# A change to a kernel

A Trainium2 kernel in Tile. Each change is traced through the code before it is run; then its result is given, and at the end why.

## The inputs

From the reference program:

~~~python
D_MODEL = 1024
BATCH = 1
SEQ = 2048
DEPTH = 1
DEC_BATCH = 8
DEC_SEQ = 8
PAST_LEN = 1024
PAGE_SIZE = 128
MIX_WIDTH = D_MODEL
SB_HEADS = 8
SB_HEAD_DIM = (MIX_WIDTH // 2) // SB_HEADS
SB_WIDTH = SB_HEADS * SB_HEAD_DIM
SB_BLOCK = 128
SB_BIAS_HI = -5.0
SB_BIAS_LO = -9.0
DN_HEADS = 4
DN_HEAD_DIM = (MIX_WIDTH - SB_WIDTH) // DN_HEADS
DN_WIDTH = DN_HEADS * DN_HEAD_DIM
DN_CONV = 4
DN_CHUNK = 64
D_FF = 256 * ((8 * D_MODEL // 3 + 255) // 256)
FFN_CONV = 3
NORM_EPS = 1e-6
N_MOD = 6
IN_COLS = 3 * SB_WIDTH + 3 * DN_WIDTH + 2 * DN_HEADS + DN_WIDTH
kernel_name = 'hybrid_stickbreak_gdn_convffn_adaln_step'
~~~

The reference program's inputs, by name, type and shape:

~~~text
x_prompt: float32 [1, 2048, 1024]
x_sample: float32 [8, 8, 1024]
c_prompt: float32 [1, 1024]
c_sample: float32 [8, 1024]
cache_k: float32 [1, 80, 128, 8, 64]
cache_v: float32 [1, 80, 128, 8, 64]
page_table: int32 [8, 8]
state_delta: float32 [1, 8, 4, 128, 128]
state_dn_conv: float32 [1, 8, 3, 1536]
state_ffn_conv: float32 [1, 8, 2, 5632]
w_ada: float32 [1, 1024, 6144]
b_ada: float32 [1, 6144]
g_attn_norm: float32 [1, 1024]
w_in: float32 [1, 1024, 3592]
g_q: float32 [1, 64]
g_k: float32 [1, 64]
sb_bias: float32 [1, 8]
g_sb_out: float32 [1, 64]
w_dn_conv: float32 [1, 4, 1536]
a_log: float32 [1, 4]
dt_bias: float32 [1, 4]
g_dn_out: float32 [1, 128]
w_out: float32 [1, 1024, 1024]
g_ffn_norm: float32 [1, 1024]
w_up: float32 [1, 1024, 5632]
w_ffn_conv: float32 [1, 3, 5632]
w_down: float32 [1, 2816, 1024]
~~~

## The kernel

This version passes the check below. Parts that the changes do not touch are left out, as marked.

~~~python
from contextlib import ExitStack
import concourse.bass as bass
import concourse.tile as tile
from concourse import mybir
from concourse._compat import with_exitstack
from concourse.masks import make_identity
F32 = mybir.dt.float32
F32R = mybir.dt.float32r
I32 = mybir.dt.int32
AF = mybir.ActivationFunctionType
ALU = mybir.AluOpType
AX = mybir.AxisListType
PSUM = bass.MemoryType.PSUM
DRAM = bass.MemoryType.DRAM
D = 1024
KD = D // 128
NP = 2048
NB, NS = 8, 8
T = NP + NB * NS
NT = T // 128 + 1
H, HD = 8, 64
DH, DD = 4, 128
# ... lines 23 to 29 left out
def rows(t):
    return min(128, T - 128 * t)
def bc(ap, shape, dim):
    return ap.unsqueeze(dim).to_broadcast(shape)
# ... lines 34 to 42 left out
):
    nc = tc.nc
    dve, act, pool, pe, sp = nc.vector, nc.scalar, nc.gpsimd, nc.tensor, nc.sync
    xs = [x_prompt[0][128 * t:128 * t + 128, :] for t in range(16)]
# ... lines 47 to 70 left out
    ident = ctile([128, 128], "ident")
# ... lines 72 to 74 left out
    def select(out, in_, pattern, op, fill, base, cm):
        pool.affine_select(out=out, in_=in_, pattern=pattern, compare_op=op,
                           fill=fill, base=base, channel_multiplier=cm)
    def tri(name, n=128, blk=None, cond=None, on=1.0, off=0.0, pl=const):
        m = pl.tile([n, n], F32, name=name)
# ... lines 80 to 85 left out
            select(v, v, [[blk, n // blk], [0, blk]], ALU.is_ge, off, blk - 1, -1)
        return m
    GE, GT = ALU.is_ge, ALU.is_gt
    P_GT_F = (1, -1, 0, GT)
    F_GE_P = (-1, 1, 0, GE)
# ... lines 91 to 114 stand in the diff
    B1 = ctile([128, KD, 9], "B1")
    A2 = ctile([128, KD, 9], "A2")
    B2 = ctile([128, KD, 9], "B2")
    cT = ctile([128, KD, 32], "cT")
    mod12 = ctile([128, 2, 512], "mod12")
    ba = ctile([128, NT, 8], "ba")
    dve.memset(ba, 0.0)
    beta, Gc, eg, neg, es, egl, cc, sk, ssq_q = (
        ctile([128, NT, DH], n) for n in ("beta", "Gc", "eg", "neg", "es", "egl", "cc", "sk", "ssq_q"))
    mhalf = ctile([128, 4], "mhalf")
    pool.memset(mhalf, -0.5)
    egs = ctile([128, NB, DH], "egs")
# ... lines 127 to 132 left out
    def rsqrt(pl, x, n, scale, name):
        k = x.shape[1]
        s = pl.tile([128, 16], F32, name=name + "_s", tag="rsq_s", bufs=4)
        act.activation(s[:n, :k], x, AF.Sqrt, bias=epst[:n], scale=scale)
        r = pl.tile([128, 16], F32, name=name + "_r", tag="rsq_r", bufs=4)
        dve.reciprocal(r[:n, :k], s[:n, :k])
        return r
    def rsqrt_pow(pl, x, n, k, scale, name):
        m = pl.tile([128, 4], F32, name=name + "_m", tag="rsl_m", bufs=3)
        dve.tensor_scalar(out=m[:n, :k], in0=x, scalar1=scale, scalar2=EPS, op0=ALU.mult, op1=ALU.add)
        r = pl.tile([128, 4], F32, name=name + "_r", tag="rsl_r", bufs=3)
# ... lines 144 to 161 stand in the diff
        dve.tensor_tensor(out=md, in0=mp, in1=bada, op=ALU.add)
# ... lines 163 to 169 stand in the diff
                src = tp[:, 32 * c:32 * c + 9]
                if dst is B1 or dst is B2:
                    dve.tensor_copy(dst[:, k, :], src)
                else:
# ... lines 174 to 227 stand in the diff
            for a, b in ((lh, rh), (lh, rl), (ll, rh)):
                pe.matmul(out, lhsT=a(k), rhs=b(k), start=(i == 0), stop=(i == 3 * nk - 1))
                i += 1
    def split_rows(pl, src, nk, n, tag, bufs, rb):
        out = []
        for k in range(nk):
            raw = pl.tile([128, n], F32, name=tag + "r", tag=tag + "r", bufs=rb)
            sp.dma_start(out=raw, in_=src[128 * k:128 * k + 128, :])
            w = pl.tile([128, 2, n], F32R, name=tag, tag=tag, bufs=bufs)
            act.copy(w[:, 0, :], raw)
            dve.tensor_tensor(out=w[:, 1, :], in0=raw, in1=w[:, 0, :], op=ALU.subtract)
            out.append(w)
# ... lines 240 to 275 stand in the diff
            sp.dma_start(out=cdr[0:4, :], in_=w_dn_conv[0][:, cs_])
            sp.dma_start(out=cdr[4:28, :], in_=state_dn_conv[0].rearrange("b i c -> (b i) c")[:, cs_])
            tp = ps1.tile([128, 512], F32, name="tpd", tag="tp", bufs=1)
            for c in range(4):
                pe.transpose(tp[:, 28 * c:28 * c + 28], cdr[:, 128 * c:128 * c + 128], ident[:28, :28])
            dve.tensor_copy(cwd[:, 4 * g:4 * g + 4, :], tp[:, :112].rearrange("p (c r) -> p c r", r=28))
        cst_d = p1a.tile([128, 12, 27], F32, name="cst_d")
        for c2 in range(6):
            w = split_rows(p1, W[:, 1536 + 256 * c2:1792 + 256 * c2], KD, 256, "w", 10, 3)
            for ci in range(2):
# ... lines 286 to 318 stand in the diff
            tp = ps1.tile([128, 512], F32, name="tpo", tag="tp", bufs=1)
            for i in range(4):
                pe.transpose(tp[:27, 128 * i:128 * i + 128], cst_d[:, 4 * c + i, :], ident)
            so = p1a.tile([27, 512], F32, name="so", tag="so", bufs=1)
            act.copy(so, tp[:27, :])
# ... lines 324 to 326 left out
    with tc.tile_pool(name="p1b", bufs=1, side="right", reuse_waits="tile") as p1b:
        ones = p1b.tile([128, 128], F32, name="ones")
        pool.memset(ones, 1.0)
        pen2 = {128: tri("pen2", cond=[F_GE_P], on=0.0, off=-BIG, pl=p1b),
# ... lines 331 to 343 left out
        act.activation(na, na, AF.Ln, bias=1.0)
# ... lines 345 to 358 left out
        for r, c0, c1 in ((128, 0, 16), (64, 16, 17)):
# ... lines 360 to 430 left out
        def ev_qk(g_b, isk, o):
            def f(t, r, ps):
                sq = p1b.tile([128, 256], F32, name="sq", tag="sq", bufs=1)
                act.activation(sq[:r], ps[:r, :256], AF.Square)
                ss = p1b.tile([128, 4], F32, name="ss", tag="ss", bufs=2)
                dve.tensor_reduce(out=ss[:r], in_=sq[:r].rearrange("p (h d) -> p h d", d=HD), axis=AX.X, op=ALU.add)
                rr, _ = rsqrt_pow(p1b, ss[:r], r, 4, 1.0 / HD, "qk")
# ... lines 438 to 458 left out
        def block_inverse(n, load, n_p, store):
# ... lines 460 to 465 left out
            for i in range(1, n):
                pr = p1b.tile([128, 1024], F32, name="pr", tag="pr", bufs=1)[:, :i * i].rearrange("p (a b) -> p a b", b=i)
# ... lines 468 to 472 left out
        def inverse_half(half):
            def load(Ns):
                for tt in range(8):
                    for h in range(DH):
                        p_ = 16 * tt + 4 * h
                        v = sp_s[8 * half + tt, 0:32, 0, 128 * h:128 * h + 32]
                        src = bass.AP(v.tensor, v.offset, [[32 * 2048 + 32, 4], [2048, 32], [1, 32]])
# ... lines 480 to 486 left out
        def inverse_sample():
            def load8(Ns):
                for h in range(DH):
                    v = sp_s[16, 0:8, 0, 128 * h:128 * h + 8]
                    src = bass.AP(v.tensor, v.offset, [[8 * 2048 + 8, 8], [2048, 8], [1, 8]])
# ... lines 492 to 495 left out
        def side():
# ... lines 497 to 511 left out
        todo, slot = side(), [0]
        def extra(t):
            slot[0] += 1
            if slot[0] % 3 == 0:
                next(todo, None)
        for c0, ev in ((1024, ev_v(0)), (1280, ev_v(256)), (512, ev_qk(gk_b, True, 0)), (768, ev_qk(gk_b, True, 256)),
                       (0, ev_qk(gq_b, False, 0)), (256, ev_qk(gq_b, False, 256))):
            tok_chunk(c0, 256, ev, extra)
        for _ in todo:
            pass
    p1.release()
    ps1.release()
    hpool.release()
    at_p = tc.alloc_tile_pool(name="at", bufs=1, side="left", reuse_waits="tile")
    ps3 = tc.alloc_tile_pool(name="atps", bufs=1, space=PSUM, reuse_waits="tile")
    ps2 = tc.alloc_tile_pool(name="dlps", bufs=1, space=PSUM, reuse_waits="tile")
# ... lines 528 to 542 stand in the diff
            for kind, n in ((1, r), (2, 128), (3, 128)):
# ... lines 544 to 550 stand in the diff
            for b in range(4):
                sl = slice(32 * b, 32 * b + 32)
# ... lines 553 to 559 stand in the diff
                for h in range(DH):
                    pe.matmul(qp[f2, h, 0:32], lhsT=Nm[f1, h, f2], rhs=Dm[f1, h, f1], start=True, stop=True,
                              tile_position=(a, a + 32))
                act.copy(rt[f2, :, 0:32], qp[f2, :, 0:32])
            ff = dtile("ff")
            for a in (0, 64):
                f1, f2 = slice(a, a + 32), slice(a + 32, a + 64)
                for h in range(DH):
                    pe.matmul(ff[f1, h, 0:32], lhsT=rt[f2, h, 0:32], rhs=Fm[f2, h, f2], start=True, stop=True,
                              tile_position=(a + 32, a))
                    if a == 0:
                        pe.matmul(ff[f2, h, 0:32], lhsT=Fm[f2, h, f2], rhs=rt[f2, h, 0:32], start=True, stop=True,
                                  tile_position=(a + 32, a + 32))
                dve.tensor_tensor(out=Fm[f1, :, f2], in0=Fm[f1, :, f2], in1=ff[f1, :, 0:32], op=ALU.subtract)
# ... lines 574 to 580 stand in the diff
                          tile_position=(0, 64))
            act.copy(rt2[hi], qp[hi, :, 0:64])
            ff = dtile("ff2")
            for h in range(DH):
                pe.matmul(ff[lo, h, 0:64], lhsT=rt2[hi, h, :], rhs=Fm[hi, h, hi], start=True, stop=True,
                          tile_position=(64, 0))
            dve.tensor_tensor(out=Fm[lo, :, hi], in0=Fm[lo, :, hi], in1=ff[lo, :, 0:64], op=ALU.subtract)
        else:
            Fm = FD[:, 0]
            fsv = fs_s.rearrange("(h b) j i -> b j h i", h=DH)
            for b in range(NB):
# ... lines 592 to 604 left out
                S0 = p2.tile([128, NB, 128], F32, name="S0", tag="S0", bufs=1)
# ... lines 606 to 625 left out
        if t < 16:
# ... lines 627 to 629 left out
            for h in range(DH):
                dve.scalar_tensor_tensor(out=S[:, h, :], in0=S[:, h, :], scalar=egl[:, t, h:h + 1],
                                         in1=sn[:, h, :], op0=ALU.mult, op1=ALU.add)
# ... lines 633 to 635 left out
        for h in range(DH):
            pe.matmul(op[:r, h, :], lhsT=it[:r, h, :r], rhs=vn[:r, h, :], start=True, stop=True)
        dve.tensor_tensor(out=oq[:r], in0=oq[:r], in1=op[:r], op=ALU.add)
        sp.dma_start(out=om_s[tsl, 512:1024], in_=oq[:r].rearrange("p h c -> p (h c)"))
        if t == 16:
# ... lines 641 to 647 stand in the diff
                    sn = dtile("sns")
                    for b in range(4):
                        pe.matmul(sn[:, b, :], lhsT=km[:, 4 * b4 + b, :], rhs=vn[:64, h, :], start=True, stop=True)
                    for b in range(4):
                        j = 4 * b4 + b
                        dve.scalar_tensor_tensor(out=S0[:, j, :], in0=S0[:, j, :], scalar=egs[:, j, h:h + 1],
                                                 in1=sn[:, b, :], op0=ALU.mult, op1=ALU.add)
# ... lines 655 to 660 stand in the diff
                v = at_p.tile([128, 4, 128], F32, name="v", tag="v", bufs=6)
                sp.dma_start(out=v, in_=vp2[gs, 128 * p:128 * p + 128].rearrange("(t p) c -> p t c", p=128))
                VS[g] = v
                QS = []
                for e in range(2):
                    h = 2 * p + e
                    for x, nm in ((0, "kh"), (1, "kl")):
                        t_ = at_p.tile([128, 512], F32R, name=nm, tag=nm, bufs=9)
# ... lines 669 to 671 left out
                    q = at_p.tile([128, 512], F32R, name="q", tag="q", bufs=4)
# ... lines 673 to 677 left out
                for c in range(g, -1, -1):
                    diag = c == g
                    aT = {}
                    for e in range(2):
                        h = 2 * p + e
                        halves = []
                        for i2 in range(2):
                            sg = at_p.tile([128, 2, 512], F32, name="sg", tag="sg", bufs=5)
                            P = at_p.tile([128, 2, 513], F32, name="P", tag="P", bufs=6)
# ... lines 687 to 713 left out
                            last[e, i2] = P
                            halves.append(sg)
                        for kb in range(4):
                            i0 = kb if diag else 0
                            tp = ps3.tile([128, 512], F32, name="tpa", tag="tp", bufs=2)
# ... lines 719 to 725 stand in the diff
                        c0 = 128 * kb if diag else 0
                        for e in range(2):
# ... lines 728 to 733 stand in the diff
                for i in range(4):
                    pe.transpose(tp[:, 128 * i:128 * i + 128], of[:, 128 * i:128 * i + 128], ident)
# ... lines 736 to 744 stand in the diff
        mr = p4.tile([8, 128], F32, name="mr")
        pool.memset(mr, 1.0)
        v = mr.rearrange("p (a b) -> p a b", b=8)
        select(v, v, [[0, 16], [1, 8]], GT, 0.0, 0, -1)
        mh = p4.tile([2, 128], F32, name="mh")
# ... lines 750 to 753 left out
        tp = dtile("tpsm")
        pe.transpose(tp[:, 0, :8], mr, ident[:8, :8])
        pe.transpose(tp[:, 0, 8:10], mh, ident[:2, :2])
# ... lines 757 to 759 left out
        sp.dma_start(out=qsm, in_=qs_s)
        ksm = p4.tile([64, 512], F32, name="ksm")
        sp.dma_start(out=ksm, in_=ks2)
# ... lines 763 to 765 left out
        tp = dtile("tps").rearrange("p a (b c) -> p a b c", b=2)
        for p in range(4):
            pe.transpose(tp[:, p, 0, :], qsm[:, 128 * p:128 * p + 128], ident[:64, :64])
            pe.transpose(tp[:, p, 1, :], ksm[:, 128 * p:128 * p + 128], ident[:64, :64])
# ... lines 770 to 773 left out
        oa = p4.tile([128, NB, HD], F32, name="oa")
        ck = cache_k[0].rearrange("n t h d -> n t (h d)")
        cv = cache_v[0].rearrange("n t h d -> n t (h d)")
        for b in range(NB):
            po = ps2.tile([128, 128], F32, name="pos", tag="d", bufs=3)
            vsm = p4.tile([8, 512], F32, name="vsm", tag="vsm", bufs=1)
# ... lines 780 to 785 stand in the diff
                    vpg = p4.tile([128, 4, 512], F32, name="vpg", tag="vpg", bufs=1)
                    for j in range(4):
                        i = b * NPAGE + 4 * c + j
                        dq_ = sp if b % 2 else pool
                        pg = dq_.value_load(pt[0:1, i:i + 1], min_val=0, max_val=PHYS - 1)
                        kpg = p4.tile([128, 512], F32, name="kpg", tag="kpg", bufs=2)
# ... lines 792 to 794 left out
                        for p in range(4):
                            pe.transpose(tp[:, p, :], kpg[:, 128 * p:128 * p + 128], ident)
                        (act.copy if j % 2 else dve.tensor_copy)(kTb[:, :, 128 * j:128 * j + 128], tp)
                z = ps2.tile([128, 512], F32, name="zs", tag="d", bufs=3)
                for p in range(4):
                    rhs = kTb[:, p, :] if c < 2 else kn[:, p, 8 * b:8 * b + 8]
                    pe.matmul(z[32 * p:32 * p + 32, :n], lhsT=qbd[:, p, b, :], rhs=rhs, start=True, stop=True,
                              tile_position=(0, 32 * p))
# ... lines 803 to 806 left out
                P = p4.tile([128, 513], F32, name="Ps", tag="Ps", bufs=2)
# ... lines 808 to 815 left out
                prev = P
                tp = dtile("tpt")
                aT = p4.tile([128, 4, 128], F32, name="aTs", tag="aTs", bufs=1)
# ... lines 819 to 821 left out
                else:
                    for j in range(4):
                        pe.transpose(tp[:, j, :], sg[:, 128 * j:128 * j + 128], ident)
                    act.copy(aT, tp)
                for j in range(1 if c == 2 else 4):
                    for p in range(4):
# ... lines 828 to 830 left out
                        pe.matmul(po[32 * p:32 * p + 32, :], lhsT=aT[:kk_, j, 32 * p:32 * p + 32], rhs=rhs,
                                  start=(c == 2), stop=(c == 0 and j == 3), tile_position=(0, 32 * p))
            dve.tensor_scalar(out=oa[:, b, :], in0=po[:, 0:64], scalar1=m0[:, 0:1], scalar2=None, op0=ALU.mult)
            dve.scalar_tensor_tensor(out=oa[:, b, :], in0=po[:, 64:128], scalar=m0[:, 1:2], in1=oa[:, b, :],
                                     op0=ALU.mult, op1=ALU.add)
# ... lines 836 to 845 stand in the diff
    def gate_rows(pl, ps, half, r, t):
        g = pl.tile([128, D], F32, name="gt", tag=f"gt{int(t == 16)}", bufs=1)
        for c in range(2):
            row0 = 32 * (c + (0 if half == 0 else 2))
            p_ = ps.tile([128, 512], F32, name="gtp", tag="mm", bufs=4)
            sel = pl.tile([128, 128], F32, name="gsel", tag="gsel", bufs=2)
            if t < 16:
                dve.tensor_copy(sel, ident[:, row0:row0 + 1].to_broadcast([128, 128]))
            else:
                dve.tensor_copy(sel[:, :64].rearrange("p (b t) -> p b t", t=8),
                                bc(ident[:, row0 + 1:row0 + 9], [128, 8, 8], 2))
# ... lines 857 to 866 stand in the diff
            om = p5.tile([128, D], F32, name="om", tag="om", bufs=2)
            sp.dma_start(out=om[:r], in_=om_s[sl, :])
            zg = p5.tile([128, 512], F32, name="zgt", tag="zgt", bufs=2)
            sp.dma_start(out=zg[:r], in_=zg_s[sl, :])
            x = p5.tile([128, D], F32, name="x", tag="x", bufs=3)
            sp.dma_start(out=x[:r], in_=xs[t])
            sq = p5.tile([128, D], F32, name="osq", tag="osq", bufs=2)
            act.activation(sq[:r], om[:r], AF.Square)
            ss = p5.tile([128, 12], F32, name="oss", tag="oss", bufs=2)
            dve.tensor_reduce(out=ss[:r, 0:8], in_=sq[:r, :512].rearrange("p (h d) -> p h d", d=HD), axis=AX.X, op=ALU.add)
            dve.tensor_reduce(out=ss[:r, 8:12], in_=sq[:r, 512:].rearrange("p (h d) -> p h d", d=DD), axis=AX.X, op=ALU.add)
            dve.tensor_scalar(out=ss[:r, 0:8], in0=ss[:r, 0:8], scalar1=1.0 / HD, scalar2=EPS, op0=ALU.mult, op1=ALU.add)
# ... lines 879 to 894 left out
            for c in range(2):
# ... lines 896 to 901 left out
                dve.tensor_tensor(out=ml_[:, 4 * c:4 * c + 4, :r], in0=m32[:, :, :r], in1=mh_[:, 4 * c:4 * c + 4, :r],
                                  op=ALU.subtract)
            return x, mh_, ml_
        def middle(t, x, mh_, ml_):
            r = rows(t)
            sl = slice(128 * t, 128 * t + r)
            g = gtp_ if t < 16 else gts_
            x1 = p5.tile([128, D], F32, name="x1", tag="x1", bufs=2)
            for c in range(2):
                cs_ = slice(512 * c, 512 * c + 512)
                ps = ps5.tile([128, 512], F32, name="omm", tag="mm", bufs=4)
# ... lines 913 to 919 stand in the diff
            r = rows(t)
            sl = slice(128 * t, 128 * t + r)
            sq2 = p5.tile([128, D], F32, name="sq2", tag="osq", bufs=2)
            s2 = p5.tile([128, 1], F32, name="s2", tag="s2", bufs=2)
            act.activation(sq2[:r], x1[:r], AF.Square, accum_out=s2[:r])
            r2 = rsqrt(p5, s2[:r], r, 1.0 / D, "n2")
            xn = p5.tile([128, D], F32, name="xn", tag="xn", bufs=2)
            act.activation(xn[:r], x1[:r], AF.Copy, scale=r2[:r, 0:1])
            h32 = p5.tile([128, KD, 128], F32, name="h32", tag="h32", bufs=2)
            for c in range(2):
# ... lines 930 to 932 left out
                if t < 16:
                    for k in range(4):
                        kk_ = 4 * c + k
                        act.activation(h32[:, kk_, :], tp[:, k, :], AF.Identity, bias=B2[:, kk_, 0:1],
                                       scale=A2[:, kk_, 0:1])
                else:
                    ks_ = slice(4 * c, 4 * c + 4)
                    v = h32[:, ks_, :r].rearrange("p k (b t) -> p k b t", t=NS)
                    dve.tensor_tensor(out=v, in0=tp[:, :, :r].rearrange("p k (b t) -> p k b t", t=NS),
                                      in1=bc(A2[:, ks_, 1:9], [128, 4, NB, NS], 3), op=ALU.mult)
                    dve.tensor_tensor(out=v, in0=v, in1=bc(B2[:, ks_, 1:9], [128, 4, NB, NS], 3), op=ALU.add)
            sp.dma_start(out=h2_s[:, sl].rearrange("(k p) t -> p k t", p=128), in_=h32[:, :, :r])
        f, m = {0: front(0)}, {}
        for t in range(NT + 1):
            if t + 1 < NT:
                f[t + 1] = front(t + 1)
            if t < NT:
# ... lines 950 to 955 stand in the diff
    with tc.tile_pool(name="p7", bufs=1, side="right", reuse_waits="tile") as p7, \
            tc.tile_pool(name="p7ps", bufs=1, space=PSUM, reuse_waits="tile") as ps7:
        def raw7(shape):
            t_ = p7.tile([128, 512], F32, name="raw", tag="raw", bufs=3)
            return t_
        def load_w(j):
            out = []
            wv = w_up[0].rearrange("(k p) (x f) -> p k x f", p=128, x=2)
            for k2 in range(4):
                raw = raw7(None).rearrange("p (k x f) -> p k x f", k=2, x=2)
                for kk_ in range(2):
                    sp.dma_start(out=raw[:, kk_], in_=wv[:, 2 * k2 + kk_, :, 128 * j:128 * j + 128])
# ... lines 968 to 973 left out
        for g, (b0, n) in enumerate(BLK):
            for k in range(KD):
                raw = raw7(None)
# ... lines 977 to 981 left out
        for g in range(11):
            cfr = raw7(None)
            cs_ = slice(512 * g, 512 * g + 512)
# ... lines 985 to 990 left out
        for j in range(NF):
# ... lines 992 to 994 left out
            prev = [None, None]
            for g, (b0, n) in enumerate(BLK):
                npr = min(n, NP - b0)
                res = []
                for i in range(2):
                    c = j + NF * i
                    ps = ps7.tile([128, 512], F32, name="up", tag="up", bufs=6)
                    mm3(ps[:, :n], lambda k: w[k // 2][:, 0, k % 2, i, :], lambda k: w[k // 2][:, 1, k % 2, i, :],
                        lambda k: h2h[g][:, k, :], lambda k: h2l[g][:, k, :], KD)
                    pre = p7.tile([128, 426], F32, name="fpre", tag=f"fpre{i}", bufs=2)
# ... lines 1005 to 1015 left out
                    if npr < n:
                        dve.tensor_copy(cst_f[:, c, 0:2], pre[:, npr:npr + 2])
                        pr = p7.tile([128, NB, 10], F32, name="fprs", tag="fprs", bufs=2)
# ... lines 1019 to 1039 left out
    with tc.tile_pool(name="p8", bufs=1, side="left", reuse_waits="tile") as p8, \
            tc.tile_pool(name="p8ps", bufs=1, space=PSUM, reuse_waits="tile") as ps8:
        gtp_, gts_ = gate_rows(p8, ps8, 1, 128, 0), gate_rows(p8, ps8, 1, 64, 16)
        for c in range(2):
            cs_ = slice(512 * c, 512 * c + 512)
            wds = split_rows(p8, w_down[0][:, cs_], NF, 512, "wd", 24, 4)
            for t in range(NT):
                r = rows(t)
                sl = slice(128 * t, 128 * t + r)
                at = p8.tile([128, NF, 128], F32, name="at", tag="at", bufs=2)
                sp.dma_start(out=at[:, :, :r], in_=act_s[:, sl].rearrange("(k p) t -> p k t", p=128))
                x1 = p8.tile([128, 512], F32, name="x1", tag="x1", bufs=2)
# ... lines 1052 to 1056 left out
                ps = ps8.tile([128, 512], F32, name="dmm", tag="mm", bufs=4)
# ... lines 1058 to 1074 left out
def kernel(**inputs):
    import numpy as _np
    import concourse.bacc as _bacc
    import concourse.tile as _tile
# ... lines 1079 to 1081 left out
    arrays, args = {}, []
    for name in _INS:
        a = _np.ascontiguousarray(inputs[name])
        arrays[f"in_{name}_dram"] = a
        args.append(nc.dram_tensor(f"in_{name}_dram", a.shape, _mybir.dt.from_np(a.dtype), kind="ExternalInput").ap())
# ... lines 1087 to 1093 stand in the diff
~~~

## The check

Each version is built for the chip and then run in the instruction-level simulator with its race detector on. The run must end, and the outputs must be finite and agree with the reference within bounds. A version can fail by a data race, a semaphore race, a deadlock, NaN or inf, wrong values, a read of memory that it has not written, or a refusal by the build. The simulator fills memory that was never written with NaN and refuses most reads of bytes that still belong to an earlier tile. Tile gives a tile its slot at its first write; tiles of one tag take their slots in the order in which the code first writes them, while other ready work may be reordered; a deadlock over slots is found when the kernel is built.

## Change 1, to the kernel above

~~~diff
--- before.py
+++ after.py
@@ -91,24 +91,24 @@
     mask01 = tri("mask01", cond=[P_GT_F])
     gq_b = ctile([128, 64], "gq_b")
     gk_b = ctile([128, 64], "gk_b")
-    sp.dma_start(out=gq_b, in_=g_q[0].partition_broadcast(128))
-    sp.dma_start(out=gk_b, in_=g_k[0].partition_broadcast(128))
+    pool.dma_start(out=gq_b, in_=g_q[0].partition_broadcast(128))
+    pool.dma_start(out=gk_b, in_=g_k[0].partition_broadcast(128))
     act.mul(gq_b, gq_b, HD ** -0.5)
     bias_b = ctile([128, H], "bias_b")
-    sp.dma_start(out=bias_b, in_=sb_bias[0].partition_broadcast(128))
+    pool.dma_start(out=bias_b, in_=sb_bias[0].partition_broadcast(128))
     alog_b = ctile([128, DH], "alog_b")
-    sp.dma_start(out=alog_b, in_=a_log[0].partition_broadcast(128))
+    pool.dma_start(out=alog_b, in_=a_log[0].partition_broadcast(128))
     dtb_b = ctile([128, DH], "dtb_b")
-    sp.dma_start(out=dtb_b, in_=dt_bias[0].partition_broadcast(128))
+    pool.dma_start(out=dtb_b, in_=dt_bias[0].partition_broadcast(128))
     brow = ctile([128, 1], "brow")
     dve.memset(brow, 0.0)
     for h in range(H):
         p0 = 32 * (h // 2) + 8 * (h % 2)
-        sp.dma_start(out=brow[p0:p0 + 8, :], in_=sb_bias[0, h:h + 1].partition_broadcast(8))
+        pool.dma_start(out=brow[p0:p0 + 8, :], in_=sb_bias[0, h:h + 1].partition_broadcast(8))
     gout = ctile([128, 2], "gout")
-    sp.dma_start(out=gout[0:64, 0:1], in_=g_sb_out[0].unsqueeze(1))
-    sp.dma_start(out=gout[64:128, 0:1], in_=g_sb_out[0].unsqueeze(1))
-    sp.dma_start(out=gout[:, 1:2], in_=g_dn_out[0].unsqueeze(1))
+    pool.dma_start(out=gout[0:64, 0:1], in_=g_sb_out[0].unsqueeze(1))
+    pool.dma_start(out=gout[64:128, 0:1], in_=g_sb_out[0].unsqueeze(1))
+    pool.dma_start(out=gout[:, 1:2], in_=g_dn_out[0].unsqueeze(1))
     gnT = ctile([128, 16], "gnT")
     cwd = ctile([128, 12, 28], "cwd")
     A1 = ctile([128, KD, 9], "A1")
@@ -144,18 +144,24 @@
         pool.tensor_tensor(out=r[:n, :k], in0=m[:n, :k], in1=mhalf[:n, :k], op=ALU.pow)
         return r, m
     hpool = tc.alloc_tile_pool(name="hT", bufs=1, side="left", reuse_waits="tile")
-    hh = [hpool.tile([128, KD, min(512, T - 512 * g)], F32R, name=f"hh{g}") for g in range(5)]
-    hl = [hpool.tile([128, KD, min(512, T - 512 * g)], F32R, name=f"hl{g}") for g in range(5)]
-    def mod_rows(pl, ps, j, md, bufs, tag, nb):
-        mp = ps.tile([128, 512], F32, name="mp", tag=tag, bufs=nb)
+    GT_ = [(0, 1, 2, 3), (4, 5, 6), (7, 8, 9), (10, 11, 12), (13, 14, 15, 16)]
+    GB = [(128 * ts[0], sum(rows(t) for t in ts)) for ts in GT_]
+    hh, hl = [], []
+    for g, (b0, n) in enumerate(GB):
+        hh.append(hpool.tile([128, KD, n], F32R, name=f"hh{g}"))
+        hl.append(hpool.tile([128, KD, n], F32R, name=f"hl{g}"))
+    def mod_rows(pl, ps, j, md, tag, bufs):
+        mp = ps.tile([128, 512], F32, name="mp", tag="d", bufs=3)
         for k in range(KD):
-            for c in range(4):
-                n = 4 * j + c
-                wt = pl.tile([128, 512], F32, name="wada", tag="wada", bufs=bufs)
-                sp.dma_start(out=wt, in_=w_ada[0][128 * k:128 * k + 128, 512 * n:512 * n + 512])
-                pe.matmul(mp[32 * c:32 * c + 32, :], lhsT=cT[:, k, :], rhs=wt,
-                          start=(k == 0), stop=(k == KD - 1), tile_position=(0, 32 * c))
-        bada = pl.tile([128, 512], F32, name="bada", tag="bada", bufs=1)
+            for c2 in range(2):
+                wt = pl.tile([128, 1024], F32, name="wada", tag=tag, bufs=bufs)
+                n = 2048 * j + 1024 * c2
+                sp.dma_start(out=wt, in_=w_ada[0][128 * k:128 * k + 128, n:n + 1024])
+                for c1 in range(2):
+                    c = 2 * c2 + c1
+                    pe.matmul(mp[32 * c:32 * c + 32, :], lhsT=cT[:, k, :], rhs=wt[:, 512 * c1:512 * c1 + 512],
+                              start=(k == 0), stop=(k == KD - 1), tile_position=(0, 32 * c))
+        bada = pl.tile([128, 1024], F32, name="bada", tag=tag, bufs=bufs)[:, :512]
         for c in range(4):
             n = 4 * j + c
             sp.dma_start(out=bada[32 * c:32 * c + 32], in_=b_ada[0, 512 * n:512 * n + 512].partition_broadcast(32))
@@ -163,7 +169,7 @@
         want = {0: [(0, B1, 0), (1, B1, 0), (2, A1, 2), (3, A1, 2)],
                 1: [(2, B2, 2), (3, B2, 2)], 2: [(0, A2, 0), (1, A2, 0)]}[j]
         for q in range(4):
-            tp = ps.tile([128, 512], F32, name="tpm", tag=tag, bufs=nb)
+            tp = ps.tile([128, 512], F32, name="tpm", tag="d", bufs=3)
             pe.transpose(tp[:, :128], md[:, 128 * q:128 * q + 128], ident)
             for c, dst, c0 in want:
                 k = 4 * (c - c0) + q
@@ -174,54 +180,8 @@
                     g0 = 0 if dst is A1 else 8
                     dve.tensor_scalar(out=dst[:, k, :], in0=src, scalar1=1.0, scalar2=gnT[:, g0 + k:g0 + k + 1],
                                       op0=ALU.add, op1=ALU.mult)
-    with tc.tile_pool(name="p0", bufs=1, side="right", reuse_waits="tile") as p0, \
-            tc.tile_pool(name="p0ps", bufs=2, space=PSUM) as ps0:
-        craw = p0.tile([9, D], F32, name="craw")
-        sp.dma_start(out=craw[0:1, :], in_=c_prompt)
-        sp.dma_start(out=craw[1:9, :], in_=c_sample)
-        gn = p0.tile([16, 128], F32, name="gn")
-        sp.dma_start(out=gn[0:8, :], in_=g_attn_norm[0].rearrange("(k p) -> k p", p=128))
-        sp.dma_start(out=gn[8:16, :], in_=g_ffn_norm[0].rearrange("(k p) -> k p", p=128))
-        act.activation(craw, craw, AF.Silu)
-        dve.memset(cT, 0.0)
-        tp = ps0.tile([128, 512], F32, name="tpc", tag="tp")
-        for k in range(KD):
-            pe.transpose(tp[:, 9 * k:9 * k + 9], craw[:, 128 * k:128 * k + 128], ident[:9, :9])
-        dve.tensor_copy(cT[:, :, 0:9], tp[:, :72].rearrange("p (k c) -> p k c", c=9))
-        tp = ps0.tile([128, 512], F32, name="tpg", tag="tp")
-        pe.transpose(tp[:, :16], gn, ident[:16, :16])
-        dve.tensor_copy(gnT, tp[:, :16])
-        md0 = p0.tile([128, 512], F32, name="md0")
-        mod_rows(p0, ps0, 0, md0, 8, "mp", 2)
-        for g in range(5):
-            ts = range(4 * g, min(4 * g + 4, NT))
-            xn = []
-            for t in ts:
-                n = rows(t)
-                x = p0.tile([128, D], F32, name="nx", tag="nx", bufs=6)
-                sp.dma_start(out=x[:n], in_=xs[t])
-                junk = p0.tile([128, D], F32, name="nj", tag="nj", bufs=1)
-                ss = p0.tile([128, 1], F32, name="nss", tag="nss", bufs=4)
-                act.activation(junk[:n], x[:n], AF.Square, accum_out=ss[:n])
-                r = rsqrt(p0, ss[:n], n, 1.0 / D, "nr")
-                dve.tensor_scalar(out=x[:n], in0=x[:n], scalar1=r[:n, 0:1], scalar2=None, op0=ALU.mult)
-                xn.append(x)
-            W = sum(rows(t) for t in ts)
-            for k in range(KD):
-                tp = ps0.tile([128, 512], F32, name="ntp", tag="ntp", bufs=3)
-                for i, t in enumerate(ts):
-                    n = rows(t)
-                    pe.transpose(tp[:, 128 * i:128 * i + n], xn[i][:n, 128 * k:128 * k + 128], ident[:n, :n])
-                h32 = p0.tile([128, 512], F32, name="h32", tag="h32", bufs=2)
-                if g < 4:
-                    act.activation(h32[:, :W], tp[:, :W], AF.Identity, bias=B1[:, k, 0:1], scale=A1[:, k, 0:1])
-                else:
-                    v = h32[:, :W].rearrange("p (b t) -> p b t", t=NS)
-                    dve.tensor_tensor(out=v, in0=tp[:, :W].rearrange("p (b t) -> p b t", t=NS),
-                                      in1=bc(A1[:, k, 1:9], [128, NB, NS], 2), op=ALU.mult)
-                    dve.tensor_tensor(out=v, in0=v, in1=bc(B1[:, k, 1:9], [128, NB, NS], 2), op=ALU.add)
-                dve.tensor_copy(hh[g][:, k, :], h32[:, :W])
-                dve.tensor_tensor(out=hl[g][:, k, :], in0=h32[:, :W], in1=hh[g][:, k, :], op=ALU.subtract)
+    p1 = tc.alloc_tile_pool(name="p1", bufs=1, side="right", reuse_waits="tile")
+    ps1 = tc.alloc_tile_pool(name="p1ps", bufs=1, space=PSUM, reuse_waits="tile")
     def mm3(out, lh, ll, rh, rl, nk):
         i = 0
         for k in range(nk):
@@ -240,36 +200,96 @@
         return out
     W = w_in[0]
     def htok(h, t):
-        r = rows(t)
-        return lambda k: h[t // 4][:, k, 128 * (t % 4):128 * (t % 4) + r]
-    FBLK = [(512 * g, min(512, T - 512 * g)) for g in range(5)]
-    p1 = tc.alloc_tile_pool(name="p1", bufs=1, side="right", reuse_waits="tile")
-    ps1 = tc.alloc_tile_pool(name="p1ps", bufs=1, space=PSUM, reuse_waits="tile")
-    def tok_chunk(c0, n, evac, extra=None):
-        w = split_rows(p1, W[:, c0:c0 + n], KD, 260, "w", 10, 3) if n == 260 else \
-            split_rows(p1, W[:, c0:c0 + n], KD, n, "w", 10, 3)
+        g = [i for i, ts in enumerate(GT_) if t in ts][0]
+        o = 128 * t - GB[g][0]
+        return lambda k: h[g][:, k, o:o + rows(t)]
+    def tok_chunk(c0, n, evac, extra=None, before=None):
+        w = split_rows(p1, W[:, c0:c0 + n], KD, n, "w", 10, 3)
         for t in range(NT):
+            if before is not None:
+                before(t)
             r = rows(t)
             ps = ps1.tile([128, 512], F32, name="tm", tag="mm", bufs=4)
             mm3(ps[:r, :n], htok(hh, t), htok(hl, t), lambda k: w[k][:, 0, :], lambda k: w[k][:, 1, :], KD)
             evac(t, r, ps)
             if extra is not None:
                 extra(t)
-    with tc.tile_pool(name="p1a", bufs=1, side="right", reuse_waits="tile") as p1a:
-        def ev_z(c):
+    with tc.tile_pool(name="p0", bufs=1, side="right", reuse_waits="tile") as p0:
+        def big(name):
+            return p0.tile([128, D], F32, name=name, tag="big", bufs=8)
+        craw = big("craw")
+        sp.dma_start(out=craw[0:1, :], in_=c_prompt)
+        sp.dma_start(out=craw[1:9, :], in_=c_sample)
+        def load_x(t):
+            x = big("nx")
+            sp.dma_start(out=x[:rows(t)], in_=xs[t])
+            return x
+        xg = {t: load_x(t) for t in range(4)}
+        gn = p0.tile([16, 128], F32, name="gn")
+        sp.dma_start(out=gn[0:8, :], in_=g_attn_norm[0].rearrange("(k p) -> k p", p=128))
+        sp.dma_start(out=gn[8:16, :], in_=g_ffn_norm[0].rearrange("(k p) -> k p", p=128))
+        act.activation(craw[:9], craw[:9], AF.Silu)
+        dve.memset(cT, 0.0)
+        tp = ps1.tile([128, 512], F32, name="tpc", tag="d", bufs=3)
+        for k in range(KD):
+            pe.transpose(tp[:, 9 * k:9 * k + 9], craw[:9, 128 * k:128 * k + 128], ident[:9, :9])
+        dve.tensor_copy(cT[:, :, 0:9], tp[:, :72].rearrange("p (k c) -> p k c", c=9))
+        tp = ps1.tile([128, 512], F32, name="tpg", tag="d", bufs=3)
+        pe.transpose(tp[:, :16], gn, ident[:16, :16])
+        dve.tensor_copy(gnT, tp[:, :16])
+        def norm_x(t):
+            n, x = rows(t), xg[t]
+            junk = big("nj")
+            ss = p0.tile([128, 1], F32, name="nss", tag="nss", bufs=4)
+            act.activation(junk[:n], x[:n], AF.Square, accum_out=ss[:n])
+            r, _ = rsqrt_pow(p0, ss[:n], n, 1, 1.0 / D, "nr")
+            dve.tensor_scalar(out=x[:n], in0=x[:n], scalar1=r[:n, 0:1], scalar2=None, op0=ALU.mult)
+        for t in range(4):
+            norm_x(t)
+        md0 = big("md0")[:, :512]
+        mod_rows(p0, ps1, 0, md0, "big", 8)
+        def make_h(g):
+            ts, W_ = GT_[g], GB[g][1]
+            for k in range(KD):
+                tp = ps1.tile([128, 512], F32, name="ntp", tag="d", bufs=3)
+                for i, t in enumerate(ts):
+                    n = rows(t)
+                    pe.transpose(tp[:, 128 * i:128 * i + n], xg[t][:n, 128 * k:128 * k + 128], ident[:n, :n])
+                h32 = p0.tile([128, 512], F32, name="h32", tag="h32", bufs=2)
+                w = min(W_, NP - GB[g][0])
+                act.activation(h32[:, :w], tp[:, :w], AF.Identity, bias=B1[:, k, 0:1], scale=A1[:, k, 0:1])
+                if w < W_:
+                    v = h32[:, w:W_].rearrange("p (b t) -> p b t", t=NS)
+                    dve.tensor_tensor(out=v, in0=tp[:, w:W_].rearrange("p (b t) -> p b t", t=NS),
+                                      in1=bc(A1[:, k, 1:9], [128, NB, NS], 2), op=ALU.mult)
+                    dve.tensor_tensor(out=v, in0=v, in1=bc(B1[:, k, 1:9], [128, NB, NS], 2), op=ALU.add)
+                dve.tensor_copy(hh[g][:, k, :], h32[:, :W_])
+                dve.tensor_tensor(out=hl[g][:, k, :], in0=h32[:, :W_], in1=hh[g][:, k, :], op=ALU.subtract)
+        def ev_z(pl, c):
             def f(t, r, ps):
                 o = 8 if c == 0 else 0
                 if c == 0:
                     dve.tensor_copy(ba[:r, t, :], ps[:r, 0:8])
-                y = p1a.tile([128, 260], F32, name="zg", tag="ev", bufs=3)
+                y = pl.tile([128, 260], F32, name="zg", tag="ev", bufs=2)
                 act.activation(y[:r, o:260], ps[:r, o:260], AF.Silu)
                 z0 = 260 * c + o - 8
                 sp.dma_start(out=zg_s[128 * t:128 * t + r, z0:z0 + 260 - o], in_=y[:r, o:260])
             return f
-        for c in (0, 1):
-            tok_chunk(3072 + 260 * c, 260, ev_z(c))
+        def next_group(t):
+            for g, ts in enumerate(GT_):
+                if t == ts[0]:
+                    if g:
+                        for u in ts:
+                            norm_x(u)
+                    make_h(g)
+                    if g < 4:
+                        for u in GT_[g + 1]:
+                            xg[u] = load_x(u)
+        tok_chunk(3072, 260, ev_z(p0, 0), before=next_group)
+    with tc.tile_pool(name="p1a", bufs=1, side="right", reuse_waits="tile") as p1a:
+        tok_chunk(3332, 260, ev_z(p1a, 1))
         for j in (1, 2):
-            mod_rows(p1a, ps1, j, mod12[:, j - 1, :], 6, "d", 3)
+            mod_rows(p1a, ps1, j, mod12[:, j - 1, :], "wada", 3)
         for g in range(3):
             cdr = p1a.tile([28, 512], F32, name="cdr", tag="cdr", bufs=1)
             cs_ = slice(512 * g, 512 * g + 512)
@@ -286,33 +306,32 @@
                 c = 2 * c2 + ci
                 fs = slice(128 * ci, 128 * ci + 128)
                 prev = None
-                for g, (b0, n) in enumerate(FBLK):
+                for g, (b0, n) in enumerate(GB):
+                    npr = min(n, NP - b0)
                     ps = ps1.tile([128, 512], F32, name="fm", tag="mm", bufs=4)
                     mm3(ps[:, :n], lambda k: w[k][:, 0, fs], lambda k: w[k][:, 1, fs],
                         lambda k: hh[g][:, k, :], lambda k: hl[g][:, k, :], KD)
                     out = p1a.tile([128, 512], F32, name="dno", tag="dno", bufs=2)
-                    if g < 4:
-                        pre = p1a.tile([128, 515], F32, name="pre", tag="pre", bufs=2)
-                        if prev is None:
-                            dve.memset(pre[:, 0:3], 0.0)
-                        else:
-                            dve.tensor_copy(pre[:, 0:3], prev[:, 512:515])
-                        act.copy(pre[:, 3:515], ps)
-                        prev = pre
-                        src = lambda i: pre[:, i:i + 512]
-                        dst = out
+                    pre = p1a.tile([128, 515], F32, name="pre", tag="pre", bufs=2)
+                    if prev is None:
+                        dve.memset(pre[:, 0:3], 0.0)
                     else:
-                        dve.tensor_copy(cst_d[:, c, 0:3], prev[:, 512:515])
+                        dve.tensor_copy(pre[:, 0:3], prev[0][:, prev[1]:prev[1] + 3])
+                    act.copy(pre[:, 3:3 + npr], ps[:, :npr])
+                    prev = (pre, npr)
+                    def conv(dst, src):
+                        dve.tensor_scalar(out=dst, in0=src(0), scalar1=cwd[:, c, 0:1], scalar2=None, op0=ALU.mult)
+                        for i in range(1, 4):
+                            dve.scalar_tensor_tensor(out=dst, in0=src(i), scalar=cwd[:, c, i:i + 1],
+                                                     in1=dst, op0=ALU.mult, op1=ALU.add)
+                    conv(out[:, :npr], lambda i: pre[:, i:i + npr])
+                    if npr < n:
+                        dve.tensor_copy(cst_d[:, c, 0:3], pre[:, npr:npr + 3])
                         pr = p1a.tile([128, NB, 11], F32, name="pres", tag="pres", bufs=2)
                         dve.tensor_copy(pr[:, :, 0:3], cwd[:, c, 4:28].rearrange("p (b i) -> p b i", i=3))
-                        act.copy(pr[:, :, 3:11], ps[:, :n].rearrange("p (b t) -> p b t", t=NS))
+                        act.copy(pr[:, :, 3:11], ps[:, npr:n].rearrange("p (b t) -> p b t", t=NS))
                         dve.tensor_copy(cst_d[:, c, 3:27].rearrange("p (b i) -> p b i", i=3), pr[:, :, 8:11])
-                        src = lambda i: pr[:, :, i:i + 8]
-                        dst = out[:, :n].rearrange("p (b t) -> p b t", t=NS)
-                    dve.tensor_scalar(out=dst, in0=src(0), scalar1=cwd[:, c, 0:1], scalar2=None, op0=ALU.mult)
-                    for i in range(1, 4):
-                        dve.scalar_tensor_tensor(out=dst, in0=src(i), scalar=cwd[:, c, i:i + 1],
-                                                 in1=dst, op0=ALU.mult, op1=ALU.add)
+                        conv(out[:, npr:n].rearrange("p (b t) -> p b t", t=NS), lambda i: pr[:, :, i:i + 8])
                     act.activation(out[:, :n], out[:, :n], AF.Silu)
                     sp.dma_start(out=dn_s[128 * c:128 * c + 128, b0:b0 + n], in_=out[:, :n])
         for c in range(3):
@@ -528,15 +547,16 @@
     def dtile(name):
         return ps2.tile([128, DH, 128], F32, name=name, tag="d", bufs=3)
     p2 = tc.alloc_tile_pool(name="p2", bufs=1, side="right", reuse_waits="tile")
+    p4 = tc.alloc_tile_pool(name="p4", bufs=1, side="right", reuse_waits="tile")
     S = p2.tile([128, DH, 128], F32, name="S")
     dve.memset(S, 0.0)
     def stage2(t):
         r = rows(t)
         tsl = slice(128 * t, 128 * t + r)
-        dT = p2.tile([128, 2, DH, 128], F32, name="dT", tag="dT", bufs=2)
+        dT = p2.tile([128, 2, DH, 128], F32, name="dT", tag="dT", bufs=1)
         sp.dma_start(out=dT[:, :, :, :r].rearrange("p a h t -> p (a h) t"),
                      in_=dn_s[0:1024, tsl].rearrange("(c p) t -> p c t", p=128))
-        s_ = p2.tile([128, 4, DH, 128], F32, name="s_", tag="s_", bufs=2)
+        s_ = p2.tile([128, 4, DH, 128], F32, name="s_", tag="s_", bufs=1)
         if r == 128:
             sp.dma_start(out=s_.rearrange("p k h c -> p k (h c)"), in_=sp_s[t])
         else:
@@ -544,7 +564,7 @@
                 sp.dma_start(out=s_[:r, kind, :, :n],
                              in_=sp_s[t, :r, kind, :].rearrange("p (h c) -> p h c", h=DH)[:, :, :n])
         Nm, it, kd, bv = (s_[:, i] for i in range(4))
-        FD = p2.tile([128, 2, DH, 128], F32, name="FD", tag="FD", bufs=2)
+        FD = p2.tile([128, 2, DH, 128], F32, name="FD", tag="FD", bufs=1)
         pool.memset(FD[:r, :, :, :r], 0.0)
         if r == 128:
             fdv = fd_s.rearrange("x (t h b) j i -> x t b j h i", h=DH, b=4)
@@ -553,7 +573,7 @@
                 for x in range(2):
                     sp.dma_start(out=FD[sl, x, :, sl], in_=fdv[x, t, b])
             Fm, Dm = FD[:, 0], FD[:, 1]
-            rt = p2.tile([128, DH, 64], F32, name="rt", tag="rt", bufs=2)
+            rt = p2.tile([128, DH, 64], F32, name="rt", tag="rt", bufs=1)
             qp = dtile("qp")
             for a in (0, 64):
                 f1, f2 = slice(a, a + 32), slice(a + 32, a + 64)
@@ -574,7 +594,7 @@
                 if a == 0:
                     dve.tensor_tensor(out=Dm[f2, :, f1], in0=Dm[f2, :, f1], in1=ff[f2, :, 0:32], op=ALU.subtract)
             lo, hi = slice(0, 64), slice(64, 128)
-            rt2 = p2.tile([128, DH, 64], F32, name="rt2", tag="rt", bufs=2)
+            rt2 = p2.tile([128, DH, 64], F32, name="rt2", tag="rt", bufs=1)
             qp = dtile("qp2")
             for h in range(DH):
                 pe.matmul(qp[hi, h, 0:64], lhsT=Nm[lo, h, hi], rhs=Dm[lo, h, lo], start=True, stop=True,
@@ -641,7 +661,7 @@
             for h in range(DH):
                 S0 = p2.tile([128, NB, 128], F32, name="S0", tag="S0", bufs=1)
                 sp.dma_start(out=S0, in_=state_delta[0][:, h].rearrange("b d e -> d b e"))
-                km = p2.tile([64, NB, 128], F32, name="km", tag="s_", bufs=2, padded_shape=[128, 16, 128])
+                km = p2.tile([64, NB, 128], F32, name="km", tag="dT", bufs=1)
                 dve.tensor_tensor(out=km, in0=bc(kd[:64, h, :], [64, NB, 128], 1),
                                   in1=bc(bmask, [64, NB, 128], 2), op=ALU.mult)
                 for b4 in range(2):
@@ -655,6 +675,7 @@
                 sp.dma_start(out=ds_sample[0][:, h].rearrange("b d e -> d b e"), in_=S0)
     def attention():
         for p in range(4):
+            yield "pair", p
             KS, VS = {}, {}
             for g in range(4):
                 gs = slice(512 * g, 512 * g + 512)
@@ -719,7 +740,7 @@
                             for i in range(i0, 4):
                                 pe.transpose(tp[:, 128 * i:128 * i + 128],
                                              halves[i // 2][:, i % 2, 128 * kb:128 * kb + 128], ident)
-                            a_ = at_p.tile([128, 512], F32, name="aT", tag="aT", bufs=10)
+                            a_ = at_p.tile([128, 512], F32, name="aT", tag="aT", bufs=8)
                             act.copy(a_[:, 128 * i0:], tp[:, 128 * i0:])
                             aT[e, kb] = a_
                     for kb in range(4):
@@ -728,6 +749,7 @@
                             pe.matmul(po[64 * e:64 * e + 64, c0:], lhsT=VS[c][:, kb, 64 * e:64 * e + 64],
                                       rhs=aT[e, kb][:, c0:], start=(diag and kb == 0), stop=(c == 0 and kb == 3),
                                       tile_position=(0, 64 * e))
+                    yield "unit", (c == g)
                 of = at_p.tile([128, 512], F32, name="of", tag="of", bufs=1)
                 act.copy(of, po)
                 tp = ps3.tile([128, 512], F32, name="tpo", tag="tp", bufs=2)
@@ -736,9 +758,6 @@
                 ob = at_p.tile([128, 4, 128], F32, name="ob", tag="ob", bufs=1)
                 dve.tensor_copy(ob, tp.rearrange("p (a b) -> p a b", a=4))
                 sp.dma_start(out=om_s[gs, 128 * p:128 * p + 128].rearrange("(t p) c -> p t c", p=128), in_=ob)
-    for t in range(NT):
-        stage2(t)
-    p2.release()
     def sample_attention(p4):
         pt = p4.tile([1, 64], I32, name="pt")
         sp.dma_start(out=pt, in_=page_table.rearrange("(o b) n -> o (b n)", o=1))
@@ -780,6 +799,7 @@
             sp.dma_start(out=vsm, in_=vs2[8 * b:8 * b + 8, :])
             prev = None
             for c in (2, 1, 0):
+                yield
                 n = 8 if c == 2 else 512
                 if c < 2:
                     kTb = p4.tile([128, 4, 512], F32, name="kTb", tag="kTb", bufs=1)
@@ -836,10 +856,38 @@
         for h in range(H):
             p0_ = 32 * (h // 2) + 8 * (h % 2)
             sp.dma_start(out=om_s[NP:T, 64 * h:64 * h + 64].rearrange("(b t) d -> t b d", t=8), in_=oa[p0_:p0_ + 8])
-    p4 = tc.alloc_tile_pool(name="p4", bufs=1, side="right", reuse_waits="tile")
-    sample_attention(p4)
-    p4.release()
-    attention()
+    def delta():
+        for t in range(NT):
+            stage2(t)
+            yield
+    fill = [[delta(), NT, 0], [sample_attention(p4), 3 * NB + 1, 0]]
+    done, total = 0, 30 * 0.9
+    for what, x in attention():
+        if what == "unit":
+            done += 0.6 if x else 1.0
+            for f in fill:
+                while f[0] is not None and f[2] < f[1] * done / total:
+                    f[2] += 1
+                    if next(f[0], f) is f:
+                        f[0] = None
+        elif x == 3:
+            for f in fill:
+                if f[0] is not None:
+                    for _ in f[0]:
+                        pass
+            p4.release()
+            p2.release()
+            p5w = tc.alloc_tile_pool(name="p5w", bufs=1, side="right", reuse_waits="tile")
+            wos = []
+            for k in range(KD):
+                w = p5w.tile([128, 2, D], F32R, name="wo", tag="wo", bufs=8)
+                for c in range(2):
+                    raw = p5w.tile([128, 512], F32, name="wor", tag="wor", bufs=2)
+                    sp.dma_start(out=raw, in_=w_out[0][128 * k:128 * k + 128, 512 * c:512 * c + 512])
+                    act.copy(w[:, 0, 512 * c:512 * c + 512], raw)
+                    dve.tensor_tensor(out=w[:, 1, 512 * c:512 * c + 512], in0=raw, in1=w[:, 0, 512 * c:512 * c + 512],
+                                      op=ALU.subtract)
+                wos.append(w)
     at_p.release()
     ps2.release()
     ps3.release()
@@ -857,10 +905,9 @@
             pe.matmul(p_[:r], lhsT=sel[:, :r], rhs=mod12[:, half, :], start=True, stop=True)
             act.copy(g[:r, 512 * c:512 * c + 512], p_[:r])
         return g
-    with tc.tile_pool(name="p5", bufs=1, side="right", reuse_waits="tile") as p5, \
+    with tc.tile_pool(name="p5", bufs=1, side="left", reuse_waits="tile") as p5, \
             tc.tile_pool(name="p5ps", bufs=1, space=PSUM, reuse_waits="tile") as ps5:
         gtp_, gts_ = gate_rows(p5, ps5, 0, 128, 0), gate_rows(p5, ps5, 0, 64, 16)
-        wos = split_rows(p5, w_out[0], KD, D, "wo", 8, 2)
         def front(t):
             r = rows(t)
             sl = slice(128 * t, 128 * t + r)
@@ -913,7 +960,7 @@
                 mm3(ps[:r], lambda k: mh_[:, k, :r], lambda k: ml_[:, k, :r],
                     lambda k: wos[k][:, 0, cs_], lambda k: wos[k][:, 1, cs_], KD)
                 dve.tensor_tensor(out=x1[:r, cs_], in0=ps[:r], in1=g[:r, cs_], op=ALU.mult)
-                pool.tensor_tensor(out=x1[:r, cs_], in0=x1[:r, cs_], in1=x[:r, cs_], op=ALU.add)
+                dve.tensor_tensor(out=x1[:r, cs_], in0=x1[:r, cs_], in1=x[:r, cs_], op=ALU.add)
             sp.dma_start(out=x1_s[sl, :], in_=x1[:r])
             return x1
         def back(t, x1):
@@ -950,6 +997,7 @@
                 m[t] = middle(t, *f.pop(t))
             if t > 0:
                 back(t - 1, m.pop(t - 1))
+    p5w.release()
     h2pool = tc.alloc_tile_pool(name="h2T", bufs=1, side="left", reuse_waits="tile")
     h2h = [h2pool.tile([128, KD, n], F32R, name=f"h2h{g}") for g, (b0, n) in enumerate(BLK)]
     h2l = [h2pool.tile([128, KD, n], F32R, name=f"h2l{g}") for g, (b0, n) in enumerate(BLK)]
@@ -1087,7 +1135,7 @@
     for i, (shape, dtype) in enumerate(_OUTS):
         dt = _mybir.dt.from_np(_np.dtype(dtype))
         args.append(nc.dram_tensor(f"out_{i}_dram", shape, dt, kind="ExternalOutput").ap())
-    with _tile.TileContext(nc) as tc:
+    with _tile.TileContext(nc, schedule_with_timeline_sim=True) as tc:
         hybrid_step(tc, *args)
     r = _run(nc, [arrays], core_ids=[0])
     return tuple(r.results[0][f"out_{i}_dram"] for i in range(len(_OUTS)))
~~~

### Trace

1. Hunks in order.
- Constant loads (`gq_b`, `gk_b`, `bias_b`, `alog_b`, `dtb_b`, `brow`, `gout`) move from `sp` to `pool`.
- `hh`/`hl` take widths from `GB`, with groups `GT_`. `mod_rows` loads `[128, 1024]` tiles, takes PSUM tag `d` and puts `bada` in the weight tag.
- Old `p0` is gone. `p1`/`ps1` open first, and new `p0` has tag `big` with 8 slots. `make_h` runs inside `tok_chunk` through `before`.
- `FBLK` is removed; the conv loop runs over `GB` with `npr`.
- `p4` opens beside `p2`. Tags `dT`, `s_`, `FD`, `rt` drop to one buffer, and `km` moves to tag `dT`. `aT` goes from 10 to 8.
- `attention`, `sample_attention` and `delta` become generators. `p5w` opens during pair 3, and `p5` moves left.
- The residual add moves from `pool` to `dve`. The context gains `schedule_with_timeline_sim=True`.

2. Constant DMAs. None casts or transposes, and each has DRAM source and SBUF destination, so a GpSimd issue is legal. `act.mul(gq_b, ...)` reads a tile-tracked destination, so its wait follows the new queue. `brow` is memset before its partial DMAs, which gives a tracked write-after-write.

3. Group arithmetic. T = 2112. `GB` = (0,512), (512,384), (896,384), (1280,384), (1664,448), and the last ends at 2112. For t = 0, g = 0 and o = 0. For t = 8, g = 2 and o = 1024 - 896 = 128, so 128:256 lies inside 384. For t = 16, g = 4 and o = 2048 - 1664 = 384, so 384:448 is in range. Both `g` and `o` are locals of one `htok` call, so the lambda captures the right values.

4. Could the eight `big` slots lock? First writes run `craw`, x0..x3, four `nj`, sixteen `wada`, `bada`, `md0`. `craw` ends with its transposes, and x0..x3 hold four slots until `make_h(0)`. The other four serve `nj`, `wada` and `bada`. `md0` is first written by `out=md, in0=mp, in1=bada`, which needs only `bada` and itself live. `make_h(0)` needs only `A1`/`B1`, which come from `md0`. x4..x6 are loaded after `make_h(0)` in the code, and at the last group x13..x16 plus one `nj` make five. No cycle appears.

5. Is anything unwritten read? `craw` now has 128 partitions, but the Silu and the transposes read `[:9]`, and the DMAs write rows 0 and 1:9. `norm_x(16)` uses n = 64, and the transposes read `xg[t][:n, ...]`. `rsqrt_pow` with k = 1 writes `m[:n, :1]`, then `pool.tensor_tensor` reads that with `mhalf[:n, :1]`, memset earlier. All operands are SBUF, so GpSimd may take them. The tuple is unpacked as `r, _`.

6. `make_h(4)`: W_ = 448 and w = min(448, 384) = 384. ACT covers 0:384. The sample branch covers 384:448, which is 8 by 8, and the fourth transpose writes exactly 384:448. For g = 1, w = W_ = 384 and the branch is skipped. `hh[g]` is written for each t's group before that t's `mm3`, because `before(t)` runs at t = 0, 4, 7, 10, 13.

7. `mod_rows`. For c2 = 1, c1 = 0: c = 2, weight columns start at 2048j + 1024 = 512(4j + 2), the same columns as before. Output quadrants are 0, 32, 64, 96 of one bank, K = 128, so all four share one row tile. The PSUM page of the Trainium skill says `first_mm` clears only the written quadrants, so four open groups in different quadrants do not disturb one another. In `p1a`, `bada` shares three `wada` slots and takes one once a matmul has released it.

8. PSUM in this phase: `mm` 4, `d` 3, `tp` 1, a total of eight banks. Each tile takes one 2 KiB bank. The new `ntp`, `tpc`, `tpg` and `mp` all name `d` with 3, so no bank is added.

9. SBUF with `p0` open, in bytes. `hh` + `hl` 2 × 8 × 2112 × 4 = 135168. `big` 32768. `h32` 4096. `gn` 512. Small statistics 320. `ev` 2112. `w` 10 × 2080 = 20800. Its raw 3168. Sum 198944. Printed constants: ident and mask01 1024, gq_b and gk_b 512, cwd 1344, A/B 1152, cT 1024, mod12 4096, ba 544, nine statistics 2592, the rest about 400 with padding, near 12700. The total is about 211600 against about 208 KiB. About 1,200 bytes remain for the constants of the left-out lines, whose sizes are not shown. Tight, with no overrun in the printed lines.

10. Conv loop. g = 0: memset 0:3, copy 3:515, `prev = (pre, 512)`. g = 1: carry is `pre[:, 512:515]`, the last three of the old block, and `npr` = 384. g = 2: carry 384:387. g = 4: npr = 384, n = 448, and `cst_d` takes 384:387. The sample part reads `ps[:, 384:448]` and writes `out[:, 384:448]`, so the Silu and DMA over `:n` read written bytes. Two `pre` buffers suffice, since the old one is read only for the carry.

11. `stage2` with single buffers. `rt` is read by the `ff` matmuls. `rt2` is first written by `act.copy(rt2[hi], ...)`, after all `rt` readers in code. `km` in tag `dT` needs t = 16's `dT` finished. The printed lines at and after `km` read `kd` (in `s_`), `vn` and `S0`, none of which is in `dT`. The readers of `dT` are in left-out lines before it. Sizes match: 8 × 128 × 4 = 4096 both.

12. Does `po` held across `yield` starve tag `d`? `po` is written at c = 2 and kept to c = 0, while a `stage2` may run between, leaving two slots. The printed sequences `qp` then `ff`, `qp2` then `ff2`, and `sns` alone need at most two: `qp` ends at the copy to `rt`. `z` and `tpt` in the sample path fit as well. The left-out middle of `stage2` could need three live; that is not shown.

13. Driver arithmetic. One pair has 10 units, 4 × 0.6 + 6 = 8.4. Three pairs give 25.2 against total 27, so `delta` advances 16 times and `sample_attention` 24. At `("pair", 3)` both are drained before the releases. `next(f[0], f) is f` detects the end, since both yield None. `x == 3` is reached only for "pair", as "unit" takes the first arm. Release is `p4` then `p2`, last in first out.

14. Pair 3 space: the printed `at` tags give 12288 + 36864 + 8192 + 20480 + 24768 + 16384 + 4096 = 123072. `p5w` is 65536 + 4096 = 69632. With constants this is about 205400, which fits. The `p2` + `p4` total cannot be formed. `wo` tiles keep shape `[128, 2, D]`, both halves are fully written for c = 0, 1, and all eight stay live until the last `mm3` in `middle` has read them.

15. Interleaved DRAM writes to `om_s`: attention has rows under 2048 and columns under 512, `stage2` columns 512 and up, sample rows 2048:2112 and columns under 512. They are disjoint. `FBLK` has no printed use left. The `dve` residual add has SBUF operands and exact in-place overlap. What the new context flag does is not shown.

16. Weighing. No printed line gives a fault. The riskiest new access is the PSUM tile `po` kept across `yield` beside `stage2`, closed as far as shown by `act.copy(rt[f2, :, 0:32], qp[f2, :, 0:32])`, which frees its bank early. What remains is a space refusal in `p0` or `p2` + `p4`, or a slot deadlock in hidden lines. The forecast is a pass.

Verdict before the run: it passes the check (chance of passing: 75 in 100).

### Result

The version passed the check.

## Why change 1 passed

A near version deadlocked:

~~~text
DeadlockException: Deadlock detected!
Tile km_17988 (needed by I-17989, InstTensorTensor from kernel.py::665) is waiting for a slot of tag 's_' of pool 'p2' (bufs=1); all of that tag's slots are held by s__17898.
Tile kpg_18125 (needed by I-18126, InstDMACopy from kernel.py::812) is waiting for a slot of tag 'kpg' (without tag= or offset=, a tile's tag is its name) of pool 'p4' (bufs=2); all of that tag's slots are held by kpg_18089, kpg_18107.
Tile S0_18009 (needed by I-18010, InstDMACopy from kernel.py::663) is waiting for a slot of tag 'S0' (without tag= or offset=, a tile's tag is its name) of pool 'p2' (bufs=1); all of that tag's slots are held by S0_17986.
[cut]
~~~

From that version to this one:

~~~diff
--- before.py
+++ after.py
@@ -662,5 +662,5 @@
                 S0 = p2.tile([128, NB, 128], F32, name="S0", tag="S0", bufs=1)
                 sp.dma_start(out=S0, in_=state_delta[0][:, h].rearrange("b d e -> d b e"))
-                km = p2.tile([64, NB, 128], F32, name="km", tag="s_", bufs=1, padded_shape=[128, 16, 128])
+                km = p2.tile([64, NB, 128], F32, name="km", tag="dT", bufs=1)
                 dve.tensor_tensor(out=km, in0=bc(kd[:64, h, :], [64, NB, 128], 1),
                                   in1=bc(bmask, [64, NB, 128], 2), op=ALU.mult)
~~~

The place most likely to break is `km` in `stage2(16)`. Its producer reads `in0=bc(kd[:64, h, :], ...)`, and `kd` is slice 2 of `s_`, so `s_` must stay live while `km` gets a slot.

The near version put `km` in tag `s_` with `bufs=1`. Its message says that `km_17988` waits for tag `s_`, held by `s__17898`, and is needed by an `InstTensorTensor`. That instruction would itself read `s_`, so the slot could never be freed. The `S0_18009` wait likely follows: the next head's `S0` needs the current one finished, which needs `km`. The `kpg` wait is likely also downstream; the message does not give its link.

This version writes `tag="dT", bufs=1`. The printed operands at and after `km` do not read `dT`, so its slot can be handed over while `s_` stays live; the `dT` readers themselves are left out. Sizes agree: 8 × 128 × 4 = 4096 bytes and 2 × 4 × 128 × 4 = 4096 bytes.

In the kernel before the change `km` also used `s_`, but with `bufs=2`, which gave it a second slot.

The rule is that a one-slot tag cannot supply a new tile whose producer still reads the old one. It follows from the code and the message. The near version gave no program.

On a chip. No chip run of this version is shown, and a pass in the simulator leaves that open.

The trace in hindsight. The forecast was right. Step 11 decided it: it put `kd` in `s_`, `km` in `dT`, and found no printed later reader of `dT`. It did not name the self-wait that the old tag would cause with one buffer, and step 16 ranked `po` as the riskier access.

Step 6 is false in "`before(t)` runs at t = 0, 4, 7, 10, 13": it is called for every t from 0 to 16, and it does its work, `make_h` included, only at those five.

Steps 9, 11, 12, 14 and 15 rested partly on left-out lines. The pass settles the doubts about space in `p0` and `p2` with `p4`, and about a build-time slot deadlock with `po` held.

To carry over. When a change cuts a tag to one buffer, check every other tile of that tag for a producer that reads a view of the tile already holding the slot, such as `kd` inside `s_`.
